# A change to a kernel

A Trainium2 kernel in raw Bass. Each change is traced through the code before it is run; then its result is given, and at the end why.

## The inputs

From the reference program:

~~~python
D_MODEL = 2048
BATCH = 1
SEQ = 256
DEPTH = 2
GRID_W = 64
N_MIXERS = 2
HEAD_DIM = 128
A_HEADS = 16
A_KV_HEADS = 4
ROPE_THETA = 10000.0
A_Q_BLOCK = 128
A_QKV_WIDTH = (A_HEADS + 2 * A_KV_HEADS) * HEAD_DIM
B_GROUPS = ((128, 1), (512, 4), (2048, 16))
B_HEADS_PER_GROUP = 8
B_Q_BLOCK = 64
B_WIDTH = len(B_GROUPS) * B_HEADS_PER_GROUP * HEAD_DIM
B_QKV_WIDTH = 3 * B_WIDTH
REL_BUCKETS = 32
REL_MAX_DISTANCE = 1024
D_FF = 5632
CONV_WIDTH = 3
EPS = 1e-6
NEG_INF = -1e30
N_A_LAYERS = (DEPTH + 1) // 2
N_B_LAYERS = DEPTH // 2
N_MIXERS_2 = 4
GROUP_WIDTH = D_MODEL // N_MIXERS_2
MIX_WIDTH = N_MIXERS_2 * GROUP_WIDTH
N_HEADS = GROUP_WIDTH // HEAD_DIM
Q_BLOCK = 128
RMS_EPS = 1e-6
NEG_INF_2 = -1e30
CMP_LEN = 32
CMP_STRIDE = 16
CMP_HIDDEN = HEAD_DIM
SEL_LEN = 64
SEL_TOPN = 16
WINDOW = 512
FORCED_BONUS = 1e6
MLA_Q_RANK = 384
MLA_KV_RANK = 128
MLA_NOPE = 128
MLA_ROPE = 64
MLA_V = 128
IN_WIDTH = sum(width for _, width in IN_SPLITS)
_drawn_inputs = setup_inputs
def setup_inputs(seed=0):
    out = dict(first_inputs(seed))
    for name, value in second_inputs(seed + 1).items():
        if name != "x":
            out[name + "_2"] = value
    return out
def setup_inputs(seed=0):
    import zlib
    import numpy as np
    out = dict(_drawn_inputs(seed))
    spreads = {}
    factors = {'a_q_gain': 8.0,
     'a_k_gain': 8.0,
     'mix_norm': 6.259,
     'conv_b': 3.063,
     'post_norm_g_2': 2.674,
     'nsa_cmp_pos_k_2': 55.004,
     'nsa_cmp_pos_v_2': 7.559,
     'mla_q_norm_g_2': 8.0,
     'mla_kv_norm_g_2': 8.0}
    for name, (base, spread) in spreads.items():
        noise = np.random.default_rng([zlib.crc32(name.encode()), seed]).standard_normal(out[name].shape)
        drawn = base * np.exp(spread * noise) if base else spread * noise
        out[name] = jnp.asarray(drawn.astype(out[name].dtype))
    for name, factor in factors.items():
        out[name] = (out[name] * factor).astype(out[name].dtype)
    return out
~~~

## The kernel

This version passes the check below. Parts that the changes do not touch are left out, as marked.

~~~python
from contextlib import ExitStack
import concourse.bass as bass
import numpy as np
from concourse import mybir
F32 = mybir.dt.float32
F32R = mybir.dt.float32r
ALU = mybir.AluOpType
ACT = mybir.ActivationFunctionType
AX_X = mybir.AxisListType.X
P = 128
TB = 2
S = TB * P
D = 2048
KT = D // P
FF = 5632
FFC = FF // P
EPS = 1e-6
# ... lines 18 to 24 left out
H2 = 4
# ... lines 26 to 31 left out
GAIN_MIX, GAIN_FFN, GAIN_PRE, GAIN_END = 0, 2 * KT, 4 * KT, 6 * KT
class Item:
    def __init__(self, kind, c0, width, chunk=None):
        self.kind, self.c0, self.width, self.chunk = kind, c0, width, chunk
# ... lines 36 to 50 left out
CHUNKS = 34
M0, R0, F0, O0 = 18, 30, 46, 66
# ... lines 53 to 64 left out
def weight_units(w):
    units = []
    def rows(m, k0, nk, c0, nc_):
# ... lines 68 to 95 left out
    for layer in range(2):
# ... lines 97 to 107 left out
def make_core(nc, w, ctx):
# ... lines 109 to 111 left out
    c.u0 = 0
    c.stages = 0
    c.sems = ExitStack()
    def sb(name, shape, dt=F32):
        return ctx.enter_context(nc.sbuf_tensor(name, shape, dt))
    c.psum = ctx.enter_context(nc.psum_tensor("bank", [P, 8, 512], F32))
    c.bank = [c.psum[:, i, :] for i in range(8)]
# ... lines 119 to 130 left out
    c.ident = sb("ident", [P, P])
    c.bcol = sb("bias_columns", [P, 2, CHUNKS])
    c.gain = sb("gain", [P, 7 * KT])
    c.eps = sb("eps", [P, 1])
    c.conv_all = sb("conv", [P, 2 * 4 * 2 * FFC])
    c.conv = [c.conv_all[:, i * 8 * FFC:(i + 1) * 8 * FFC].rearrange("p (a k) -> p a k", a=4) for i in range(2)]
    c.small = [sb(f"small{i}", [P, 68]) for i in range(2)]
# ... lines 138 to 144 left out
    c.stored = ctx.enter_context(nc.semaphore("bias_stored"))
    c.w_used = ctx.enter_context(nc.semaphore("w_used"))
    c.ssq = sb("sum_squares", [P, 2, TB, 4])
    c.stat = sb("token_stat", [P, 6, TB])
    c.row = sb("token_row", [P, S])
    (c.x_taken, c.x_squared, c.x_scaled, c.x_turned, c.h_high, c.h_low, c.r_inverted, c.r_rooted, c.row_made, c.row_ready,
     c.b_own, c.o_squared, c.o_inverted, c.o_rooted, c.x_updated, c.x_whole) = (ctx.enter_context(nc.semaphore(n)) for n in (
         "x_taken", "x_squared", "x_scaled", "x_turned", "h_high", "h_low", "r_inverted", "r_rooted", "row_made", "row_ready",
         "boundary_own", "o_squared", "o_inverted", "o_rooted", "x_updated", "x_whole"))
    c.boundaries, c.own_links = [], 0
# ... lines 155 to 196 left out
def wide_low(c, pe, u, banks, k0):
    pe.wait_ge(c.w_low, u + 1)
    wl = split_view(c, u)[1]
    for i in range(2):
        for k in range(8):
            ins = pe.matmul(banks[:, i, 0:S], wl[:, k, i * P:(i + 1) * P], c.hh[:, k0 + k, :],
                            start=False, stop=k0 + k == KT - 1, skip_group_check=True)
    return ins
class Chain:
    def __init__(self, eng, sem):
        self.eng, self.sem, self.n = eng, sem, 0
    def link(self, ins):
# ... lines 209 to 215 stand in the diff
    def sb(name, shape, dt=F32):
        return st.enter_context(c.nc.sbuf_tensor(tag + name, shape, dt))
# ... lines 218 to 224 stand in the diff
        sems.append(c.sems.enter_context(c.nc.semaphore(tag + name)))
        return sems[-1]
    st.callback(end)
    return st, sb, sem
# ... lines 229 to 237 left out
class Boundary:
    def __init__(self, c, gain_col, late, kind="add"):
        self.c, self.gain_col, self.late, self.kind = c, gain_col, late, kind
        self.n = len(c.boundaries)
        self.taken0, self.squared0, self.inverted0 = (sum(v) for v in zip((0, 0, 0), *[b.totals() for b in c.boundaries]))
        c.boundaries.append(self)
        self.unit = [None] * 4
        self.fg, self.gp, self.o, self.waste = [None] * 4, [None] * 4, None, None
    def totals(self):
        return (0 if self.kind == "load" else 8, 16 if self.kind == "final" else 8, 2 if self.kind == "final" else 1)
    def bank(self, g, t):
        return self.c.bank[SUM_BANK[g] + t]
    def cols(self, t, g):
        return self.c.x[:, t, g * 512:(g + 1) * 512]
    def link(self, dve, ins):
        c = self.c
        c.own_links += 1
        ins.then_inc(c.b_own, 1)
        dve.wait_ge(c.b_own, c.own_links)
    def take(self, dve, g):
        c = self.c
        dve.wait_ge(c.w_used, self.unit[g] + 1)
        for t in range(TB):
            dve.tensor_tensor(self.cols(t, g), self.bank(g, t), self.cols(t, g), ALU.add).then_inc(c.x_taken, 1)
    def take_gained(self, dve, g):
        c = self.c
        dve.wait_ge(c.w_used, self.unit[g] + 1)
        for t in range(TB):
            dve.tensor_tensor(self.o[:, t, g * 512:(g + 1) * 512], self.bank(g, t), self.gp[g], ALU.mult).then_inc(c.x_taken, 1)
    def square_sums(self, act, g):
        c = self.c
# ... lines 269 to 274 stand in the diff
            dve.scalar_tensor_tensor(out=self.cols(t, g), in0=self.o[:, t, g * 512:(g + 1) * 512], scalar=c.stat[:, 5, t:t + 1],
                                     in1=self.cols(t, g), op0=ALU.mult, op1=ALU.add).then_inc(c.x_updated, 1)
    def square_early(self, act, g):
        c = self.c
        act.wait_ge(c.x_taken, self.taken0 + 2 * (g + 1))
        if g:
            act.wait_ge(c.x_squared, self.squared0 + 2 * g)
        for t in range(TB):
            act.activation(self.waste[t], self.cols(t, g), ACT.Square, accum_out=c.ssq[:, 1, t, g:g + 1]).then_inc(c.x_squared, 1)
    def scale(self, dve, g):
        c = self.c
        dve.wait_ge(c.x_turned, 4 * self.n + g + 1)
        dve.wait_ge(c.x_squared, self.squared0 + self.squares_early(g))
        for t in range(TB):
            dve.tensor_tensor(self.cols(t, g), self.cols(t, g), self.fg[g], ALU.mult).then_inc(c.x_scaled, 1)
    def squares_early(self, g):
        return 2 * (g + 1)
    def turn(self, pe, g):
        c = self.c
# ... lines 294 to 311 stand in the diff
        for k in range(4):
            kt = 4 * g + k
            ins = act.activation(c.hh[:, kt, :], self.bank(g, k // 2)[:, k % 2 * S:(k % 2 + 1) * S], ACT.Copy,
# ... lines 315 to 345 left out
    def sums(self, dve, i):
        c = self.c
        q = c.ssq[:, i, :, :]
        self.link(dve, dve.tensor_tensor(q[:, :, 0:2], q[:, :, 0:2], q[:, :, 2:4], ALU.add))
        self.link(dve, dve.tensor_tensor(q[:, :, 0], q[:, :, 0], q[:, :, 1], ALU.add))
        return q[:, :, 0]
    def invert(self, dve, total, factor, out):
        c = self.c
        self.link(dve, dve.tensor_scalar(c.stat[:, 0, :], total, factor, EPS, ALU.mult, ALU.add))
        return dve.reciprocal(out, c.stat[:, 0, :])
# ... lines 356 to 361 left out
        after, ahead = self.sums(dve, 0), self.sums(dve, 1)
# ... lines 363 to 384 left out
    def take_row(self, act):
        c = self.c
        act.wait_ge(c.row_made, self.rows() + 1)
        act.activation(c.row[:, :], c.bank[0][:, 0:S], ACT.Copy).then_inc(c.row_ready, 1)
    def rows(self):
        return sum(b.kind != "load" for b in self.c.boundaries[0:self.n])
    def await_row(self, eng):
        eng.wait_ge(self.c.row_ready, self.rows() + 1)
    def enter_pe(self, pe, s):
        if self.kind == "post":
# ... lines 395 to 402 left out
            self.turn(pe, 3)
        elif s == (5 if self.kind == "final" else 3):
            self.make_row(pe)
# ... lines 406 to 413 stand in the diff
                self.high(act, 2)
                self.square(act, 0)
                self.square(act, 1)
# ... lines 417 to 425 left out
        if self.kind == "final":
# ... lines 427 to 437 left out
            elif s == 5:
# ... lines 439 to 441 left out
                for t in range(TB):
                    act.activation(c.x[:, t, :], c.x[:, t, :], ACT.Copy, scale=c.stat[:, 5, t:t + 1]).then_inc(c.x_whole, 1)
# ... lines 444 to 448 left out
            self.root(act)
        if s == 3:
            self.take_row(act)
# ... lines 452 to 459 stand in the diff
                self.update(dve, 2)
                self.low(dve, 1)
                self.update(dve, 3)
# ... lines 463 to 470 left out
            self.low(dve, 3)
        if self.kind == "final" and s in (1, 2):
            self.scale(dve, 2 * s - 2)
# ... lines 474 to 488 stand in the diff
        self.c, self.consts, self.scratch = c, consts, scratch
        self.small_rows = c.spare[0:68, 0:2 * P].rearrange("k (i p) -> k i p", i=2)
        self.conv_rows = c.spare[0:2 * FFC, 256:256 + 8 * P].rearrange("k (i a p) -> k i a p", i=2, a=4)
# ... lines 492 to 494 left out
        self.rows = c.spare[0:B_HEADS, 3072:3072 + B_GROUPS * 2 * S].rearrange("h (g n) -> h g n", g=B_GROUPS)
        self.loaded, self.filled, self.turned, self.taken = (
            sem(n) for n in ("tables_loaded", "tables_filled", "tables_turned", "tables_taken"))
    def load(self, sp):
        c, n = self.c, 0
        for i in range(2):
            for dst, src in ((self.small_rows[0:32, i, :], c.w["nsa_cmp_pos_k_2"][i]),
# ... lines 502 to 505 left out
                sp.dma_start(dst, src).then_inc(self.loaded, 16)
# ... lines 507 to 513 left out
        for layer in range(2):
# ... lines 515 to 526 left out
        c, bank = self.c, self.c.bank[7]
# ... lines 528 to 546 left out
    def take(self, dve, k):
        c, bank = self.c, self.c.bank[7]
        dve.wait_ge(self.turned, k + 1)
        if k == 0:
            for i in range(2):
                dve.tensor_copy(c.small[i][:, :], bank[:, i * P:i * P + 68])
            rows = bank[:, 2 * P:2 * P + 2 * CHUNKS].rearrange("p (l k) -> p l k", l=2)
# ... lines 554 to 568 left out
        ins = pe.transpose(bank[0:wd, at:at + n], piece, c.ident[0:n, 0:n])
# ... lines 570 to 578 left out
    def __init__(self, wait=0, lag=2):
        self.wait, self.lag = wait, lag
        self.before, self.scalar, self.vector, self.jobs = None, {}, {}, {}
def qkv_product(c, consts, n_groups, per_group, take, loads, make_side):
    st, sb, sem = stage(c)
    u0 = c.u0
    n = n_groups * per_group
    bound = Boundary(c, GAIN_MIX, (), "load")
    with st:
        gain_rows = sb("gain_rows", [7 * KT, P])
        g_loaded, g_turned, g_taken = (sem(x) for x in ("gains_loaded", "gains_turned", "gains_taken"))
        taken = sem("taken")
        side = make_side(sb, sem, taken, bound)
        own, turned, cleared = (sem(x) for x in ("own", "turned", "cleared"))
        jobs = [(g, job) for g in range(n_groups) for job in side.jobs.get(g, ())]
# ... lines 594 to 596 left out
        block = st.enter_context(c.nc.Block())
# ... lines 598 to 606 left out
        def _(sp):
            x = c.w["x"][0].rearrange("(t p) d -> p t d", p=P)
            def load_group(g):
                sp.dma_start(c.x[:, :, g * 512:(g + 1) * 512], x[:, :, g * 512:(g + 1) * 512]).then_inc(c.x_loaded[g], 16)
            sp.dma_start(c.ident[:, :], consts["ident"]).then_inc(g_loaded, 16)
            for name, at in (("mix_norm", GAIN_MIX), ("ffn_norm", GAIN_FFN), ("pre_norm_g_2", GAIN_PRE)):
                sp.dma_start(gain_rows[at:at + 2 * KT, :],
                             c.w[name].rearrange("l (k p) -> (l k) p", p=P)).then_inc(g_loaded, 16)
            sp.dma_start(gain_rows[GAIN_END:GAIN_END + KT, :],
                         c.w["final_norm"].rearrange("(k p) -> k p", p=P)).then_inc(g_loaded, 16)
            load_group(0)
            load_unit(c, sp, 0)
            load_group(1)
            load_unit(c, sp, 1)
            load_group(2)
            load_group(3)
            for u in range(2, RAW):
                load_unit(c, sp, u)
            preload(c, sp, loads)
            for j in range(n):
                load_unit(c, sp, u0 + j + RAW)
        @block.scalar
        def _(act):
# ... lines 630 to 659 left out
        def _(dve):
# ... lines 661 to 692 left out
        def _(pe):
# ... lines 694 to 728 left out
def out_product(c, per_group, bound=None):
    st, sb, sem = stage(c)
    u0 = c.u0
    n = 4 * per_group
    if bound:
        bound.unit = [u0 + (g + 1) * per_group - 1 for g in range(4)]
    with st:
        block = st.enter_context(c.nc.Block())
# ... lines 737 to 740 left out
        def _(sp):
            load_steps(c, sp, n)
        @block.scalar
        def _(act):
            split_high(c, act, u0 + 1)
            for j in range(n):
                if bound and group_before(j, 1) is not None:
                    bound.high(act, group_before(j, 1))
                if bound and group_before(j, 2) is not None:
                    bound.square(act, group_before(j, 2))
                if j < n - 1:
                    split_high(c, act, u0 + j + AHEAD)
        @block.vector
        def _(dve):
            def take(g):
                dve.wait_ge(c.w_used, u0 + (g + 1) * per_group)
                for t in range(TB):
                    cols = c.x[:, t, g * 512:(g + 1) * 512]
                    dve.tensor_tensor(cols, c.bank[SUM_BANK[g] + t], cols, ALU.add)
            split_low(c, dve, u0 + 1)
            for j in range(n):
                g = group_before(j, 0)
                if g is not None:
                    if bound:
                        bound.take(dve, g)
                    else:
                        take(g)
                if j < n - 1:
                    split_low(c, dve, u0 + j + AHEAD)
                if bound and group_before(j, 1) is not None:
                    bound.low(dve, group_before(j, 1))
            if not bound:
                take(3)
        @block.tensor
        def _(pe):
            for g in range(4):
                for q in range(per_group):
                    j = g * per_group + q
                    if bound and group_before(j, 1) is not None:
                        bound.turn(pe, group_before(j, 1))
                    u = u0 + j
                    pe.wait_ge(c.w_low, u + 1)
                    wh, wl = split_view(c, u)
                    for t in range(TB):
                        for k in range(4):
                            kt = 4 * q + k
                            ins = three(pe, c.bank[SUM_BANK[g] + t][:, :], c.yh[:, kt, t * P:(t + 1) * P],
                                        c.yl[:, kt, t * P:(t + 1) * P], wh[:, k, :], wl[:, k, :],
                                        q == 0 and k == 0, q == per_group - 1 and k == 3)
                    ins.then_inc(c.w_used, 1)
    c.u0 += n
def ffn(c, layer, enter, leave, scratch=None):
    st, sb, sem = stage(c)
    with st:
# ... lines 795 to 797 left out
        copied, added, summed, centred, conv, silu, gated, rounded, lowered, own, taken = (sem(x) for x in (
            "copied", "added", "summed", "centred", "conv", "silu", "gated", "rounded", "lowered", "own", "taken"))
        block = st.enter_context(c.nc.Block())
# ... lines 801 to 805 left out
        end = u
# ... lines 807 to 815 left out
        u0, _, slabs, _ = parts[-1]
        leave.unit = [u0 + 4 * slabs + final_unit(slabs, g, True) for g in range(4)]
        leave.waste = [v[:, 0, 2 * t:2 * t + 2, :].rearrange("p a n -> p (a n)") for t in range(TB)]
        @block.sync
        def _(sp):
            for u0, s0, slabs, _ in parts:
                for j in range(6 * slabs):
                    load_unit(c, sp, u0 + j + RAW)
        @block.scalar
        def _(act):
# ... lines 826 to 845 left out
            def leave_scalar(act, j):
                final = leave.kind == "final"
# ... lines 848 to 878 left out
        def _(dve):
# ... lines 880 to 947 left out
        def _(pe):
# ... lines 949 to 984 left out
    c.u0 = u
def turn_stage(c, jobs):
    st, sb, sem = stage(c)
    with st:
        turned, taken = sem("turned"), sem("taken")
        block = st.enter_context(c.nc.Block())
        @block.tensor
        def _(pe):
            for j, job in enumerate(jobs):
                if j >= 8:
                    pe.wait_ge(taken, j - 7)
                transpose_job(c, pe, job, c.bank[j % 8]).then_inc(turned, 1)
        @block.scalar
        def _(act):
            for j, job in enumerate(jobs):
                act.wait_ge(turned, j + 1)
                take_job(act, job, c.bank[j % 8]).then_inc(taken, 1)
def head_pieces(p, t_cols, heads):
    return [p[:, t, t_cols + h * P:t_cols + (h + 1) * P] for h in heads for t in range(TB)]
def attention(c, units, joint=False, make_tables=None):
    st, sb, sem = stage(c)
# ... lines 1006 to 1009 left out
    with st:
        prob = sb("prob", [P, 2, ns, TB, S])
        prob_t = sb("prob_t", [P, 2, ns, TB, S])
# ... lines 1013 to 1017 left out
        scored, masked, exped, weighted, turned, copied, valued, gated, rounded, lowered, joined, own = (sem(x) for x in (
# ... lines 1019 to 1021 left out
        block = st.enter_context(c.nc.Block())
        if tables:
            @block.sync
            def _(sp):
                tables.load(sp)
                tables.store(sp)
# ... lines 1028 to 1034 left out
        def _(pe):
# ... lines 1036 to 1158 left out
        def _(act):
            def exps(n):
                b = n % 2
                for s, seg in enumerate(units[n]["segs"]):
# ... lines 1163 to 1167 left out
                    for qb in range(TB):
                        pr = prob[:, b, s, qb, 0:seg["keys"]]
                        ins = act.activation(pr, pr, ACT.Exp, bias=neg[:, b, r, qb:qb + 1],
                                             accum_out=tot[:, b, s, qb:qb + 1])
# ... lines 1172 to 1192 left out
def mixer_a(c, consts, scratch, leave):
    nh = A_HEADS + A_KV
    with ExitStack() as outer:
# ... lines 1196 to 1198 left out
        gains = rb("rope_gain", [P, 2, P])
# ... lines 1200 to 1206 left out
        def make_side(sb, sem, taken, bound):
# ... lines 1208 to 1211 left out
            stat = sb("stat", [P, 2, TB, 6, 4])
            summed, rooted = sem("summed"), sem("rooted")
# ... lines 1214 to 1223 left out
            def rms(g):
                def work(act):
                    act.wait_ge(taken, 2 * (g + 1))
                    for t in range(TB):
                        for h in range(4):
                            a0 = (4 * g + h) * P
                            act.activation(square[:, :], qkv[:, t, a0:a0 + P], ACT.Square,
                                           accum_out=stat[:, 0, t, g, h:h + 1]).then_inc(summed, 1)
# ... lines 1232 to 1235 left out
            def rotation(g):
# ... lines 1237 to 1251 left out
                def add(chain, t):
# ... lines 1253 to 1274 left out
        def unit(h):
# ... lines 1276 to 1282 left out
class MixerB:
# ... lines 1284 to 1287 left out
        self.bias, self.prob, self.prob_t = sb("bias", [P, TB, 512]), sb("prob", [P, TB, 512]), sb("prob_t", [P, 1024])
# ... lines 1289 to 1292 left out
    def run(self, enter, leave):
        c = self.c
        self.enter, self.leave, self.u0 = enter, leave, c.u0
        leave.unit = [self.u0 + B_STEPS + 12 + 3 * g + 2 for g in range(4)]
        st, _, sem = stage(c)
        with st:
            (self.halved, self.taken, self.placed, self.biased, self.scored, self.masked, self.exped) = (
                sem(x) for x in ("halved", "taken", "placed", "biased", "scored", "masked", "exped"))
            (self.weighted, self.turned, self.copied, self.valued, self.gated, self.rounded, self.lowered) = (
                sem(x) for x in ("weighted", "turned", "copied", "valued", "gated", "rounded", "lowered"))
            self.own, self.added, self.roots_made, self.roots_taken = (
                sem(x) for x in ("own", "added", "roots_made", "roots_taken"))
            block = st.enter_context(c.nc.Block())
            @block.sync
            def _(sp):
                self.sync(sp)
            @block.scalar
            def _(act):
                self.scalar(act)
            @block.vector
            def _(dve):
                self.vector(dve)
            @block.tensor
            def _(pe):
                self.tensor(pe)
# ... lines 1318 to 1348 left out
    def sync(self, sp):
        c = self.c
        sp.wait_ge(c.skewed, 16 * B_GROUPS * B_HEADS)
        for s in range(B_STEPS + 24):
            for n in ([0] if s == 0 else [n for n in range(1, B_HEADS) if self.score_at(n - 1) + 1 == s]):
                if n:
                    sp.wait_ge(self.masked, n)
                for qb in range(TB):
                    for g in range(B_GROUPS):
                        at = (g * B_HEADS + n) * SKEW + S - 1
                        if g == 0:
                            src = bass.AP(self.scratch[1].tensor, at - qb, [[2 * S - 1, P], [1, S]])
                            dst = self.bias[:, qb, 0:S]
                        else:
                            src = bass.AP(self.scratch[1].tensor, at, [[2 * S, P], [1, P]])
                            dst = self.bias[:, qb, (g + 1) * P:(g + 2) * P]
                        sp.dma_start(dst, src).then_inc(self.biased, 16)
            load_unit(c, sp, self.u0 + s + RAW)
        sp.wait_ge(self.biased, 16 * 6 * B_HEADS)
    def tensor(self, pe):
        for s in range(B_STEPS + 24):
            self.enter.enter_pe(pe, s)
            self.pe_roots(pe, s)
            self.pe_heads(pe, s)
            if s < B_STEPS:
                self.pe_project(pe, s)
            else:
                self.pe_out(pe, s)
# ... lines 1377 to 1386 left out
        g, kind = m % 9 // 3, m % 3
# ... lines 1388 to 1472 left out
    def scalar(self, act):
        c = self.c
        split_high(c, act, self.u0 + 1)
        for s in range(B_STEPS + 24):
            m = self.slab_before(s)
            if m is not None and m % 3 < 2:
                bank = 4 + 2 * (m % 2)
                act.wait_ge(c.w_used, self.u0 + s)
                if m >= 2:
                    act.wait_ge(self.placed, m - 1)
                act.activation(self.ordered(m, self.tmp[:, m % 2, :, :]), c.psum[:, bank:bank + 2, S:2 * S],
                               ACT.Copy).then_inc(self.halved, 1)
            self.enter.enter_act(act, s)
            if self.group_before(s, 1) is not None:
                self.leave.high(act, self.group_before(s, 1))
            if self.group_before(s, 2) is not None:
                self.leave.square(act, self.group_before(s, 2))
            if s < B_STEPS + 23:
                split_high(c, act, self.u0 + s + AHEAD)
            self.act_heads(act, s)
# ... lines 1493 to 1508 left out
    def vector(self, dve):
        c = self.c
        chain = Chain(dve, self.own)
        self.enter.enter_dve(dve, 0)
        split_low(c, dve, self.u0 + 1)
        for s in range(B_STEPS + 24):
            if s:
                self.enter.enter_dve(dve, s)
            self.dve_weights(dve, chain, s)
            m = self.slab_before(s)
            if m is not None:
                self.dve_evict(dve, s, m)
            if s == 6:
                dve.wait_ge(self.roots_made, 1)
                dve.tensor_copy(self.split_root[:, :], c.bank[1][:, 0:TB]).then_inc(self.roots_taken, 1)
            self.dve_outputs(dve, s)
            self.dve_scores(dve, chain, s)
            self.dve_sums(dve, s)
            if s < B_STEPS + 23:
                split_low(c, dve, self.u0 + s + AHEAD)
            if self.group_before(s, 1) is not None:
                self.leave.low(dve, self.group_before(s, 1))
    def dve_evict(self, dve, s, m):
        c = self.c
        g, kind = m % 9 // 3, m % 3
        bank, slot = 4 + 2 * (m % 2), self.slot(m)
# ... lines 1535 to 1602 left out
        before = self.out_step(s - 1)
# ... lines 1604 to 1615 left out
def broadcast_row(sp, dst, row, sem):
    sp.dma_start(dst, row.unsqueeze(0).broadcast_to([P, row.shape[0]])).then_inc(sem, 16)
class Head:
    def __init__(self, kind, head, first, last, score, value, mask, score_at, turn_at, weight=None):
        self.kind, self.head, self.first, self.last = kind, head, first, last
# ... lines 1621 to 1629 left out
class Hybrid:
# ... lines 1631 to 1636 left out
        self.stage = sb("stage", [P, TB, 640])
        self.tmp = sb("tmp", [P, 2, 2, S])
        self.prob, self.prob_t, self.a = sb("prob", [P, 2, 384]), sb("prob_t", [P, 2, 384]), sb("a", [P, 2, 384])
# ... lines 1640 to 1647 left out
        self.stat = sb("stat", [P, 3, TB, 2])
# ... lines 1649 to 1725 left out
    def gate_of(self, head):
        return self.gate[head // H2 % 2][:, head % H2, :]
    def chunk_of(self, head):
        return OUT_ORDER[head // H2] * H2 + head % H2
    def gains(self):
# ... lines 1731 to 1774 stand in the diff
        for n, it in enumerate(HYBRID_ITEMS):
            if self.first[n] + it.units == s:
                return n
        return None
    def sync(self, sp):
        c, w, layer = self.c, self.c.w, self.layer
        parked = self.parked_x.rearrange("(t p) d -> p t d", p=P)
        small = [(self.tab[:, :, :, :], self.consts["rope"]), (self.cmask[:, :, :, :], self.consts["cmask"]),
# ... lines 1783 to 1785 left out
                 (self.fb[:, :], w["fox_forget_bias_2"][layer].unsqueeze(0).broadcast_to([P, H2])),
                 (self.w2[:, 0, :], w["nsa_cmp_w2_k_2"][layer]), (self.w2[:, 1, :], w["nsa_cmp_w2_v_2"][layer])]
        self.n_tables = len(small)
        for s in range(O0 + KT):
# ... lines 1790 to 1792 left out
            if s == 1:
                for dst, src in small:
                    sp.dma_start(dst, src).then_inc(self.tables_in, 16)
# ... lines 1796 to 1813 left out
            if s == 18:
                sp.wait_ge(self.product, 2)
                for k in range(3):
                    src = w["mla_w_uq_2"][layer][k * P:(k + 1) * P, :].rearrange("p (h n) -> p h n", h=H2)
                    flat = self.w_uq[k][:, H2 * P:H2 * P + H2 * 64].rearrange("p (h n) -> p h n", h=H2)
                    turned = self.w_uq[k][:, H2 * P + H2 * 64:2 * H2 * P].rearrange("p (h n) -> p h n", h=H2)
                    for dst, cols in ((self.w_uq[k][:, 0:H2 * P].rearrange("p (h n) -> p h n", h=H2), slice(0, P)),
                                      (flat, slice(P, P + 64)), (turned[:, :, 0:32], slice(P + 32, P + 64)),
                                      (turned[:, :, 32:64], slice(P, P + 32))):
                        sp.dma_start(dst, src[:, :, cols]).then_inc(self.mla_in, 16)
                sp.dma_start(self.w_ukv, w["mla_w_ukv_2"][layer]).then_inc(self.mla_in, 16)
            if s == O0 + 2:
                sp.wait_ge(self.placed, 2 * len(self.chans))
                for g in range(4):
                    broadcast_row(sp, self.leave.gp[g], w["post_norm_g_2"][layer, g * 512:(g + 1) * 512], self.gains_in)
            if s == O0 + 7:
# ... lines 1830 to 1835 stand in the diff
            self.enter.enter_pe(pe, s)
            self.pe_heads(pe, s)
            self.pe_jobs(pe, s)
            self.pe_compress(pe, s)
            if s < O0:
                self.pe_project(pe, s)
            else:
                self.pe_out(pe, s - O0)
    def pe_project(self, pe, s):
# ... lines 1845 to 1850 left out
        if n == 0:
            self.enter.await_chunks(pe, 4 * q)
        first = 4 + 2 * (n % 2)
        if it.kind == "chan":
            wide_high(c, pe, u, c.psum[:, first:first + 2, :], 8 * q)
            wide_low(c, pe, u, c.psum[:, first:first + 2, :], 8 * q).then_inc(c.w_used, 1)
# ... lines 1857 to 1887 left out
    def pe_heads(self, pe, s):
# ... lines 1889 to 1923 left out
        for it in self.heads:
            if it.score_at == s:
                taken, placed, turned = self.inputs_of(it)
# ... lines 1927 to 1951 left out
    def pe_jobs(self, pe, s):
        c, bank = self.c, self.c.bank[3]
# ... lines 1954 to 2014 left out
        if M0 + 19 <= s < M0 + 21:
            t = s - M0 - 19
            begin(15 + t)
            pe.matmul(bank[:, :], self.lat_t[:, 3, t * P:(t + 1) * P],
                      self.w_ukv.rearrange("p (h n) -> p h n", h=H2)[:, :, P:2 * P],
                      start=True, stop=True).then_inc(self.jobs, 1)
        if s == F0 + 10:
            begin(17)
            pe.wait_ge(self.rotated, 5)
            pe.matmul(bank[0:H2, 0:S], self.f[:, 2, 1, :], self.strict[:, P:3 * P], start=True, stop=False,
                      skip_group_check=True)
            pe.matmul(bank[0:H2, 0:P], self.f[:, 2, 0, :], self.strict[:, 0:P], start=False, stop=True,
                      skip_group_check=True).then_inc(self.jobs, 1)
        self.n_jobs = 18
# ... lines 2029 to 2034 stand in the diff
            chan = n is not None and HYBRID_ITEMS[n].kind == "chan"
            if chan:
                self.act_halves(act, s, n)
            self.enter.enter_act(act, s)
            if s < O0 + KT - 1:
                split_high(c, act, self.u0 + s + AHEAD)
            self.act_jobs(act, s)
            if chan:
                self.act_place(act, n)
            self.act_heads(act, s)
            self.act_other(act, s)
    def act_halves(self, act, s, n):
        c = self.c
        bank = 4 + 2 * (n % 2)
        act.wait_ge(c.w_used, self.u0 + s)
        i = self.chans.index(n)
        if i >= 2:
            act.wait_ge(self.placed, 2 * (i - 1))
        act.activation(self.tmp[:, n % 2, :, :], c.psum[:, bank:bank + 2, S:2 * S], ACT.Copy).then_inc(self.halved, 1)
# ... lines 2054 to 2065 left out
        c, bank = self.c, self.c.bank[3]
# ... lines 2067 to 2099 left out
    def act_heads(self, act, s):
# ... lines 2101 to 2109 left out
        for it in self.heads:
            b = it.n % 2
            if it.score_at == s and it.kind != "stick":
                act.wait_ge(self.masked, it.n + 1)
                for qb in range(TB):
                    at, nk = it.span(qb)
                    pr = self.prob[:, b, at:at + nk]
                    ins = act.activation(pr, pr, ACT.Exp, bias=self.neg[:, b, qb:qb + 1],
                                         accum_out=self.tot[:, b, qb:qb + 1])
# ... lines 2119 to 2123 left out
            if it.kind == "stick" and it.score_at + 1 == s:
                act.activation(self.a[:, b, :], self.a[:, b, :], ACT.Ln, bias=1.0).then_inc(self.logged, 1)
            if it.kind == "stick" and it.score_at + 2 == s:
                act.wait_ge(self.summed, it.head - 2 * H2 + 1)
                act.activation(self.prob[:, b, :], self.prob[:, b, :], ACT.Exp).then_inc(self.powered, 1)
        for it in self.heads:
            if it.last and it.value_at == s:
                act.wait_ge(self.gated, it.head + 1)
                act.activation(c.yh[:, self.chunk_of(it.head), :], self.out[:, it.head % 2, :],
                               ACT.Copy).then_inc(self.rounded, 1)
    def act_other(self, act, s):
        c = self.c
        if s in (13, 17):
            i = (s - 13) // 4
            act.wait_ge(self.product, i + 1)
            act.activation(self.hid[:, i, :], c.bank[1 + i][:, 0:N_CMP], ACT.Silu).then_inc(self.hidden, 1)
        if s == 15:
            act.wait_ge(self.taken, 2 * 4)
            act.activation(self.branch[:, :, :], self.va[:, :, 512:524], ACT.Sigmoid).then_inc(self.sigmoid, 1)
# ... lines 2143 to 2148 stand in the diff
        if s == F0 + 8:
            act.wait_ge(self.sized, 1)
            self.act_chain.link(act.activation(self.f[:, 1, :, :], self.f[:, 1, :, :], ACT.Exp))
            act.activation(self.f[:, 1, :, :], self.f[:, 1, :, :], ACT.Ln, bias=1.0).then_inc(self.f_logged, 1)
# ... lines 2153 to 2158 left out
    def destination(self, n):
        if HYBRID_ITEMS[n].kind == "tok":
            buffer, at = {0: (self.stage, 0), 2: (self.va, 0), 3: (self.va, 262), 6: (self.stage, 0), 7: (self.stage, 288),
# ... lines 2162 to 2172 left out
        chain = Chain(dve, self.own)
# ... lines 2174 to 2194 left out
        bank = 4 + 2 * (n % 2)
# ... lines 2196 to 2290 left out
    def dve_other(self, dve, chain, s):
        c, bank = self.c, self.c.bank[3]
# ... lines 2293 to 2356 left out
        if s == F0 + 9:
            dve.wait_ge(self.f_logged, 1)
            chain.link(dve.tensor_scalar(self.f[:, 0, :, :], self.f[:, 0, :, :], -1.0, 0.0, ALU.mult, ALU.max))
            dve.tensor_tensor(self.f[:, 2, :, :], self.f[:, 0, :, :], self.f[:, 1, :, :], ALU.add).then_inc(self.rotated, 1)
    def rotation(self, heads, width):
        return self.scratch[:, 0:heads * width].rearrange("p (h d) -> p h d", d=width)
def scoped(c, outer, tag):
    def sb(name, shape, dt=F32):
        return outer.enter_context(c.nc.sbuf_tensor(f"{tag}_{name}", shape, dt))
    return sb
def rotate(chain, x3, tab, t, heads, width, part, done=None):
# ... lines 2368 to 2370 left out
        ins = dve.tensor_tensor(part[:, 0:heads, o:o + hw], x3[:, :, q:q + hw],
                                tab[:, 1, t, o:o + hw].unsqueeze(1).broadcast_to([P, heads, hw]), ALU.mult)
    chain.link(ins)
    chain.link(dve.tensor_tensor(x3, x3, tab[:, 0, t, 0:width].unsqueeze(1).broadcast_to([P, heads, width]), ALU.mult))
    ins = dve.tensor_tensor(x3, x3, part[:, 0:heads, 0:width], ALU.add)
    if done is None:
# ... lines 2377 to 2435 stand in the diff
        after_a, after_b = [], []
        def leave_a():
            after_a.append(Boundary(c, GAIN_FFN, [3]))
            return after_a[0]
        def leave_b():
            after_b.append(Boundary(c, GAIN_FFN + KT, [3]))
            return after_b[0]
        mixer_a(c, consts, scratch, leave_a)
        to_b = Boundary(c, GAIN_MIX + KT, [3])
        ffn(c, 0, after_a[0], to_b, scratch)
        with ExitStack() as outer:
            MixerB(c, scratch, scoped(c, outer, "b")).run(to_b, leave_b())
        to_first = Boundary(c, GAIN_PRE, [3], "final")
        ffn(c, 1, after_b[0], to_first)
# ... lines 2450 to 2459 stand in the diff
    q = np.arange(S)[:, None]
    k = np.arange(S)[None, :]
    def tiled(m):
# ... lines 2463 to 2474 left out
    rows, cols = tables(t // 64, 32), tables(t % 64, 32)
# ... lines 2476 to 2499 left out
def kernel(**inputs):
# ... lines 2501 to 2507 left out
    for name, a in constants().items():
        arrays[f"const_{name}"] = a
        consts[name] = nc.dram_tensor(f"const_{name}", a.shape, F32, kind="ExternalInput").ap()
# ... lines 2511 to 2516 left out
~~~

## The check

Each version is built for the chip and then run in the instruction-level simulator with its race detector on. The run must end, and the outputs must be finite and agree with the reference within bounds. A version can fail by a data race, a semaphore race, a deadlock, NaN or inf, wrong values, a read of memory that it has not written, or a refusal by the build. The simulator fills memory that was never written with NaN and refuses most reads of bytes that still belong to an earlier tile. The race detector takes semaphore waits and drains, with what follows from them, as order. Queue order serves between TensorE's matmuls and transposes, except in the row-tile case below; on another engine it does not order a compute instruction's write after an earlier compute instruction's read, whatever the distance. It also counts as data races, when nothing orders them, two engines on one PSUM bank and 32-partition quadrant, reads included; two matmuls from different row tiles of one tiling mode into one bank and quadrant; and two Pool instructions in which different Q7 cores both read or both write the same 16 partitions, the cores being counted from each operand's start partition. A wait on an engine's compute instruction covers its earlier compute instructions. Most reads of SBUF or PSUM bytes last written under another tensor's name are refused, padding included.

## Change 1, to the kernel above

~~~diff
--- before.py
+++ after.py
@@ -209,7 +209,7 @@
         self.n += 1
         ins.then_inc(self.sem, 1)
         self.eng.wait_ge(self.sem, self.n)
-def stage(c):
+def stage(c, keep=False):
     st = ExitStack()
     c.stages += 1
     tag = f"st{c.stages}_"
@@ -218,7 +218,7 @@
     before, c.sems = c.sems, ExitStack()
     sems = []
     def end():
-        for s in sems:
+        for s in () if keep else sems:
             c.nc.gpsimd.sem_clear(s)
         before.close()
     def sem(name):
@@ -269,6 +269,40 @@
         act.wait_ge(c.x_taken, self.taken0 + 2 * (g + 1))
         for t in range(TB):
             act.activation(self.bank(g, t), self.bank(g, t), ACT.Square, accum_out=c.ssq[:, 1, t, g:g + 1]).then_inc(c.o_squared, 1)
+    def last_squares_act(self, act):
+        c = self.c
+        act.wait_ge(c.w_used, self.unit[3] + 1)
+        for t in range(TB):
+            act.activation(c.y[:, t * 512:(t + 1) * 512], self.bank(3, t), ACT.Square,
+                           accum_out=c.ssq[:, 1, t, 3:4]).then_inc(c.o_squared, 1)
+    def early_sums(self, dve):
+        c = self.c
+        q = c.ssq[:, 1, :, :]
+        dve.wait_ge(c.o_squared, 8 * self.leaves() + 6)
+        self.link(dve, dve.tensor_tensor(q[:, :, 0], q[:, :, 0], q[:, :, 1], ALU.add))
+        self.link(dve, dve.tensor_tensor(q[:, :, 0], q[:, :, 0], q[:, :, 2], ALU.add))
+        self.link(dve, dve.tensor_scalar(c.stat[:, 0, :], q[:, :, 0], 1.0 / D, EPS, ALU.mult, ALU.add))
+    def invert_all(self, dve):
+        c = self.c
+        dve.wait_ge(c.o_squared, 8 * self.leaves() + 8)
+        self.link(dve, dve.scalar_tensor_tensor(out=c.stat[:, 0, :], in0=c.ssq[:, 1, :, 3], scalar=1.0 / D, in1=c.stat[:, 0, :],
+                                                op0=ALU.mult, op1=ALU.add))
+        dve.reciprocal(c.stat[:, 2, :], c.stat[:, 0, :]).then_inc(c.o_inverted, 1)
+    def close_dve(self, dve):
+        self.early_sums(dve)
+        dve.wait_ge(self.c.w_used, self.unit[3] + 1)
+        for t in range(TB):
+            dve.tensor_tensor(self.o[:, t, 3 * 512:4 * 512], self.bank(3, t), self.gp[3], ALU.mult).then_inc(self.c.x_taken, 1)
+        self.invert_all(dve)
+        dve.wait_ge(self.c.o_rooted, self.leaves() + 1)
+        dve.wait_ge(self.restored, 16)
+    def close_act(self, act):
+        c = self.c
+        self.last_squares_act(act)
+        act.wait_ge(c.o_inverted, self.leaves() + 1)
+        act.activation(c.stat[:, 5, :], c.stat[:, 2, :], ACT.Sqrt).then_inc(c.o_rooted, 1)
+    def leaves(self):
+        return sum(b.kind in ("post", "end") for b in self.c.boundaries[0:self.n])
     def update(self, dve, g):
         c = self.c
         for t in range(TB):
@@ -294,18 +328,21 @@
         if self.kind == "load":
             pe.wait_ge(c.x_loaded[g], 16)
         elif self.kind == "post":
-            pe.wait_ge(c.x_updated, 8 * self.posts() + 2 * (g + 1))
+            pe.wait_ge(c.o_squared, 8 * self.leaves() + 2 * (g + 1))
+            for t in range(TB):
+                pe.wait_ge(c.x_updated, 8 * self.leaves() + 2 * g + t + 1)
+                for k in range(4):
+                    ins = pe.transpose(self.bank(g, k // 2)[:, k % 2 * S + t * P:k % 2 * S + (t + 1) * P],
+                                       c.x[:, t, (4 * g + k) * P:(4 * g + k + 1) * P], c.ident[:, :])
+            ins.then_inc(c.x_turned, 1)
+            return
         else:
             pe.wait_ge(c.x_taken, self.taken0 + 2 * (g + 1))
-        if self.kind == "post":
-            pe.wait_ge(c.o_squared, 8 * self.posts() + 2 * (g + 1))
         for k in range(4):
             for t in range(TB):
                 ins = pe.transpose(self.bank(g, k // 2)[:, k % 2 * S + t * P:k % 2 * S + (t + 1) * P],
                                    c.x[:, t, (4 * g + k) * P:(4 * g + k + 1) * P], c.ident[:, :])
         ins.then_inc(c.x_turned, 1)
-    def posts(self):
-        return sum(b.kind in ("post", "end") for b in self.c.boundaries[0:self.n])
     def high(self, act, g):
         c = self.c
         act.wait_ge(c.x_turned, 4 * self.n + g + 1)
@@ -406,8 +443,6 @@
     def enter_act(self, act, s):
         if self.kind == "post":
             if s == 0:
-                self.square_sums(act, 3)
-                self.root_sums(act)
                 self.high(act, 0)
                 self.high(act, 1)
             elif s == 1:
@@ -452,8 +487,7 @@
     def enter_dve(self, dve, s):
         if self.kind == "post":
             if s == 0:
-                self.take_gained(dve, 3)
-                self.invert_sums(dve)
+                self.close_dve(dve)
                 self.update(dve, 0)
                 self.update(dve, 1)
                 self.low(dve, 0)
@@ -474,15 +508,6 @@
             self.scale(dve, 2 * s - 1)
         if s == (4 if self.kind == "final" else 2):
             self.stats(dve)
-    def invert_sums(self, dve):
-        c = self.c
-        dve.wait_ge(c.o_squared, 8 * (self.posts() + 1))
-        self.invert(dve, self.sums(dve, 1), 1.0 / D, c.stat[:, 2, :]).then_inc(c.o_inverted, 1)
-        dve.wait_ge(c.o_rooted, self.posts() + 1)
-    def root_sums(self, act):
-        c = self.c
-        act.wait_ge(c.o_inverted, self.posts() + 1)
-        act.activation(c.stat[:, 5, :], c.stat[:, 2, :], ACT.Sqrt).then_inc(c.o_rooted, 1)
 class Tables:
     STEPS = 6
     def __init__(self, c, consts, scratch, sem):
@@ -1731,44 +1756,66 @@
         flat = self.stage[:, :, :].rearrange("p t n -> p (t n)")
         tmp = self.tmp[:, :, :, :].rearrange("p a b n -> p (a b n)")
         return [flat[:, 0:512], flat[:, 512:1024], tmp[:, 0:512], tmp[:, 512:1024]]
-    def run(self, layer, enter, leave):
-        c = self.c
-        self.layer, self.enter, self.leave = layer, enter, leave
-        self.u0, self.small = c.u0, c.small[layer]
-        leave.unit = [self.u0 + O0 + j for j in (6, 7, 14, 15)]
-        leave.gp, leave.o = self.gains(), self.o
-        enter.o = self.o
-        if enter.kind == "final":
-            enter.fg = self.gains()
-            enter.waste = [self.prob_t[:, :, :].rearrange("p b n -> p (b n)")[:, 0:512], self.prob[:, :, :].rearrange("p b n -> p (b n)")[:, 0:512]]
-        st, _, sem = stage(c)
+    def use(self, layer):
+        self.layer, self.enter, self.leave = layer, self.ends[layer], self.ends[layer + 1]
+        self.u0, self.small = self.c.u0 + layer * (O0 + KT), self.c.small[layer]
+        sems = self.layer_sems[layer]
+        (self.parked, self.restored, self.tables_in, self.w1_in0, self.w1_in1, self.mla_in, self.row_in0) = sems[0:7]
+        (self.row_in1, self.gains_in, self.final_in, self.halved, self.added, self.ranked, self.placed) = sems[7:14]
+        (self.taken, self.own, self.act_own, self.jobs, self.jobs_taken, self.scored, self.masked) = sems[14:21]
+        (self.exped, self.logged, self.summed, self.powered, self.weighted, self.turned, self.copied) = sems[21:28]
+        (self.valued, self.gated, self.rounded, self.lowered, self.blocks, self.hidden, self.product) = sems[28:35]
+        (self.sigmoid, self.rotated, self.inverted, self.rooted, self.sized, self.f_logged) = sems[35:41]
+    def run(self, ends, out):
+        c = self.c
+        self.ends = ends
+        ends[0].fg = self.gains()
+        ends[0].waste = [self.prob_t[:, :, :].rearrange("p b n -> p (b n)")[:, 0:512], self.prob[:, :, :].rearrange("p b n -> p (b n)")[:, 0:512]]
+        st, _, sem = stage(c, keep=True)
+        names = ("parked", "restored", "tables_in", "w1_in0", "w1_in1", "mla_in", "row_in0",
+                 "row_in1", "gains_in", "final_in", "halved", "added", "ranked", "placed",
+                 "taken", "own", "act_own", "jobs", "jobs_taken", "scored", "masked",
+                 "exped", "logged", "summed", "powered", "weighted", "turned", "copied",
+                 "valued", "gated", "rounded", "lowered", "blocks", "hidden", "product",
+                 "sigmoid", "rotated", "inverted", "rooted", "sized", "f_logged")
         with st:
-            (self.parked, self.restored, self.tables_in, self.w1_in0, self.w1_in1, self.mla_in, self.row_in0) = (
-                sem(x) for x in ("parked", "restored", "tables_in", "w1_in0", "w1_in1", "mla_in", "row_in0"))
-            (self.row_in1, self.gains_in, self.final_in, self.halved, self.added, self.ranked, self.placed) = (
-                sem(x) for x in ("row_in1", "gains_in", "final_in", "halved", "added", "ranked", "placed"))
-            (self.taken, self.own, self.act_own, self.jobs, self.jobs_taken, self.scored, self.masked) = (
-                sem(x) for x in ("taken", "own", "act_own", "jobs", "jobs_taken", "scored", "masked"))
-            (self.exped, self.logged, self.summed, self.powered, self.weighted, self.turned, self.copied) = (
-                sem(x) for x in ("exped", "logged", "summed", "powered", "weighted", "turned", "copied"))
-            (self.valued, self.gated, self.rounded, self.lowered, self.blocks, self.hidden, self.product) = (
-                sem(x) for x in ("valued", "gated", "rounded", "lowered", "blocks", "hidden", "product"))
-            (self.sigmoid, self.rotated, self.inverted, self.rooted, self.sized, self.f_logged) = (
-                sem(x) for x in ("sigmoid", "rotated", "inverted", "rooted", "sized", "f_logged"))
+            self.layer_sems = [[sem(f"{x}{layer}") for x in names] for layer in range(2)]
+            stored = sem("stored")
+            for layer in range(2):
+                self.use(layer)
+                self.leave.unit = [self.u0 + O0 + j for j in (6, 7, 14, 15)]
+                self.leave.gp, self.leave.o, self.leave.restored = self.gains(), self.o, self.restored
             block = st.enter_context(c.nc.Block())
             @block.sync
             def _(sp):
-                self.sync(sp)
+                for layer in range(2):
+                    self.use(layer)
+                    self.sync(sp)
+                rows = out[0].rearrange("(t p) d -> p t d", p=P)
+                for g in range(4):
+                    sp.wait_ge(c.x_updated, 8 * ends[2].leaves() + 2 * (g + 1))
+                    sp.dma_start(rows[:, :, g * 512:(g + 1) * 512], c.x[:, :, g * 512:(g + 1) * 512]).then_inc(stored, 16)
+                sp.wait_ge(stored, 64)
             @block.scalar
             def _(act):
-                self.scalar(act)
+                for layer in range(2):
+                    self.use(layer)
+                    self.scalar(act)
+                ends[2].close_act(act)
             @block.vector
             def _(dve):
-                self.vector(dve)
+                for layer in range(2):
+                    self.use(layer)
+                    self.vector(dve)
+                ends[2].close_dve(dve)
+                for g in range(4):
+                    ends[2].update(dve, g)
             @block.tensor
             def _(pe):
-                self.tensor(pe)
-        c.u0 += O0 + KT
+                for layer in range(2):
+                    self.use(layer)
+                    self.tensor(pe)
+        c.u0 += 2 * (O0 + KT)
     def item_at(self, s):
         return self.first.index(s) if s in self.first else None
     def item_before(self, s):
@@ -1830,6 +1877,7 @@
                 sp.wait_ge(self.scored, len(self.heads))
                 sp.dma_start(c.x[:, :, :], parked).then_inc(self.restored, 16)
         sp.wait_ge(self.restored, 16)
+        sp.wait_ge(self.lowered, 4 * H2)
     def tensor(self, pe):
         c = self.c
         for s in range(O0 + KT):
@@ -2029,6 +2077,8 @@
     def scalar(self, act):
         c = self.c
         self.act_chain = Chain(act, self.act_own)
+        if self.enter.kind == "post":
+            self.enter.close_act(act)
         split_high(c, act, self.u0 + 1)
         for s in range(O0 + KT):
             n = self.item_before(s)
@@ -2143,6 +2193,8 @@
         for g in range(3):
             if s == O0 + (8, 9, 15)[g]:
                 self.leave.square_sums(act, g)
+        if s == O0 + KT - 1:
+            act.activation(c.stat[:, 5, 0:1], c.eps[:, 0:1], ACT.Sqrt)
         if s == M0 + 8:
             act.wait_ge(self.inverted, 1)
             act.activation(self.stat[:, 0, :, :], self.stat[:, 2, :, :], ACT.Sqrt).then_inc(self.rooted, 1)
@@ -2377,59 +2429,6 @@
         chain.link(ins)
     else:
         ins.then_inc(done, 1)
-def post_stage(c, layer, o):
-    st, sb, sem = stage(c)
-    with st:
-        g = sb("post_gain", [P, D])
-        sq = sb("post_sq", [P, D])
-        stat = sb("post_stat", [P, 4, TB])
-        loaded, squared, inverted, rooted, own = (sem(x) for x in ("loaded", "squared", "inverted", "rooted", "own"))
-        block = st.enter_context(c.nc.Block())
-        @block.sync
-        def _(sp):
-            broadcast_row(sp, g[:, :], c.w["post_norm_g_2"][layer], loaded)
-        @block.scalar
-        def _(act):
-            for t in range(TB):
-                if t:
-                    act.wait_ge(squared, t)
-                act.activation(sq[:, :], o[:, t, :], ACT.Square, accum_out=stat[:, 0, t:t + 1]).then_inc(squared, 1)
-            act.wait_ge(inverted, 1)
-            act.activation(stat[:, 3, :], stat[:, 2, :], ACT.Sqrt).then_inc(rooted, 1)
-        @block.vector
-        def _(dve):
-            chain = Chain(dve, own)
-            dve.wait_ge(squared, 2)
-            chain.link(dve.tensor_scalar(stat[:, 1, :], stat[:, 0, :], 1.0 / D, EPS, ALU.mult, ALU.add))
-            dve.reciprocal(stat[:, 2, :], stat[:, 1, :]).then_inc(inverted, 1)
-            dve.wait_ge(rooted, 1)
-            dve.wait_ge(loaded, 16)
-            for t in range(TB):
-                chain.link(dve.scalar_tensor_tensor(out=o[:, t, :], in0=o[:, t, :], scalar=stat[:, 3, t:t + 1],
-                                                    in1=g[:, :], op0=ALU.mult, op1=ALU.mult))
-                dve.tensor_tensor(c.x[:, t, :], c.x[:, t, :], o[:, t, :], ALU.add)
-def end_stage(c, bound, out):
-    st, sb, sem = stage(c)
-    with st:
-        stored = sem("stored")
-        block = st.enter_context(c.nc.Block())
-        rows = out[0].rearrange("(t p) d -> p t d", p=P)
-        @block.sync
-        def _(sp):
-            for g in range(4):
-                sp.wait_ge(c.x_updated, 8 * bound.posts() + 2 * (g + 1))
-                sp.dma_start(rows[:, :, g * 512:(g + 1) * 512], c.x[:, :, g * 512:(g + 1) * 512]).then_inc(stored, 16)
-            sp.wait_ge(stored, 64)
-        @block.scalar
-        def _(act):
-            bound.square_sums(act, 3)
-            bound.root_sums(act)
-        @block.vector
-        def _(dve):
-            bound.take_gained(dve, 3)
-            bound.invert_sums(dve)
-            for g in range(4):
-                bound.update(dve, g)
 def build(nc, w, consts, scratch, out):
     with ExitStack() as ctx:
         c = make_core(nc, w, ctx)
@@ -2450,10 +2449,8 @@
         with ExitStack() as outer:
             hybrid = Hybrid(c, consts, scratch[2], scoped(c, outer, "hy"))
             to_second = Boundary(c, GAIN_PRE + KT, [], "post")
-            hybrid.run(0, to_first, to_second)
             to_end = Boundary(c, None, [], "end")
-            hybrid.run(1, to_second, to_end)
-            end_stage(c, to_end, out)
+            hybrid.run((to_first, to_second, to_end), out)
         c.sems.close()
 def constants():
     f = np.float32
~~~

### Trace

1. Hunks in order.
- `stage(c, keep=False)`: with `keep`, the end callback clears nothing.
- `Boundary`: new `last_squares_act`, `early_sums`, `invert_all`, `close_dve`, `close_act`, `leaves`. They touch PSUM `bank(3, t)`, `self.o`, `self.gp[3]`, `c.y`, `c.ssq[:,1]`, `c.stat` rows 0, 2, 5, and semaphores `w_used`, `o_squared`, `x_taken`, `o_inverted`, `o_rooted`, `b_own`, `restored`.
- `turn`: the post kind waits per token block on `x_updated`; loop order is t, then k.
- `enter_act` and `enter_dve`: the post s == 0 work moves to `close_act` and `close_dve`.
- `invert_sums`, `root_sums` and `posts` are removed.
- `Hybrid.run`: both layers in one block, with 82 layer semaphores plus `stored`, and the final update and store inside it.
- `sync`: an added wait on `lowered`. `scalar`: calls `close_act` for the post kind. `act_other`: a dummy Sqrt into `c.stat[:, 5, 0:1]`.
- `post_stage` and `end_stage` are removed; `build` calls `run` once.

2. `keep=True`. Does a missing clear leave stale counts? The list `names` has 41 entries, made as `f"{x}{layer}"`, so each layer has its own set starting from zero, and `use(layer)` rebinds them. `run` is called once and only `c.sems.close()` follows it. The 83 semaphores must live beside the core set within the 256 on the core, of which some are reserved; the printed core list holds a few tens. The full total cannot be formed, but nothing printed reaches the limit.

3. `use` and the closures. Every engine function calls `self.use(layer)` before its layer body, so the binding is right whenever the function is run. `self.u0 = c.u0 + layer * (O0 + KT)` = c.u0 + 82 for layer 1, and `c.u0 += 2 * (O0 + KT)` comes after the block. `leave.unit` for layer 0 is u0 + 66 + (6, 7, 14, 15), so `unit[3]` is u0 + 81, the last unit of the layer. That count agrees.

4. Counts on `o_squared`. For layer 0's leave, kind "post", `leaves()` counts earlier post or end boundaries: 0. `act_other` runs `square_sums(act, g)` for g = 0, 1, 2, two increments each: 6. `early_sums` waits for 8*0 + 6, which is met. `last_squares_act` adds two: 8. `invert_all` waits for 8. For "end", `leaves()` is 1, so the waits are 14 and 16. No deadlock arises from these counts.

5. Arithmetic. `early_sums` forms q0+q1+q2, then the total/D + EPS in `stat[:,0]`; `invert_all` adds q3/D, then takes the reciprocal into row 2; ACT takes its Sqrt into row 5. That is 1/sqrt(mean + eps). Each dependent step goes through `self.link`, which waits on `b_own`; the reciprocal comes after a linked instruction. The values are right.

6. `last_squares_act` against `close_dve`, layer 0's leave. The removed path was serial: `take_gained(dve, 3)` incremented `x_taken`, and `square_sums(act, 3)` began with `act.wait_ge(c.x_taken, self.taken0 + 2 * (g + 1))`, so ACT read `bank(3, t)` after DVE had read it. The new ACT code is:
`act.wait_ge(c.w_used, self.unit[3] + 1)` followed by `act.activation(c.y[...], self.bank(3, t), ACT.Square, ...)`.
The new DVE code is `early_sums`, then `dve.wait_ge(self.c.w_used, self.unit[3] + 1)` and `dve.tensor_tensor(self.o[...], self.bank(3, t), self.gp[3], ALU.mult)`.
Both touch the physical banks `SUM_BANK[3] + 0` and `+ 1`, all 128 partitions. Is either ordered after the other?

7. Following each possible order. ACT to DVE: before its tensor_tensor, DVE waits on `o_squared >= 6`, which group 2's squares meet, on its own `b_own`, and on `w_used`. The increments to 7 and 8 come from the last squares, and DVE waits for 8 only in `invert_all`, after both bank reads. DVE to ACT: ACT waits only on `w_used`; the `x_taken` increments from DVE's group 3 are not awaited in `last_squares_act`, and `o_inverted` is awaited after the squares. So t = 0 has ACT and DVE both released by the same matmul's increment, reading the same bank; t = 1 likewise.

8. Is a read against a read a fault? The Trainium skill's PSUM page says two different engines on one bank and quadrant at once raise `PSUM_COLLISION`, ScalarE read with VectorE read included, and that colliding reads mostly return wrong data. The check counts it as a data race. Could the different operands rescue it? `o` and `c.y` are separate outputs, but the shared input bank is what counts. No line closes this. In time the two also coincide: both are released at `w_used` = u0 + 82, each reads 512 columns of bank t = 0, then of bank t = 1. The early sums can finish ahead, since groups 0 to 2 are squared by step O0 + 15 while the last out unit is still in flight.

9. `turn` for the post kind. PE writes bank(g) after `o_squared >= 8*leaves + 2(g+1)` and `x_updated >= 8*leaves + 2g + t + 1`. The update for g = 0 follows DVE's bank reads and, through `o_rooted`, ACT's squares. Group 3's transposes need 8 on `o_squared`. This place is ordered.

10. The dummy Sqrt writes `stat[:, 5, 0:1]`, and `close_act` writes row 5 again. Between them ACT's later squares reach DVE by `o_squared` 8 and come back by `o_inverted`, and a wait on an engine's compute instruction covers its earlier compute instructions. Ordered.

11. `c.y` as the Square's waste: its declaration and the `yh`/`yl` layout are in left-out lines, so neither width nor overlap can be settled. At that point `w_used` for the last unit is awaited, so PE is done with the layer's outputs.

12. Residual table reuse. Layer 1's `sync` starts after `restored` 16 and `lowered` 4*H2 = 16, but DMAs into `tab` and `cmask` come at s == 1 behind left-out unit pacing; not decided here. The `restored` wait before `update` in `close_dve` covers the reload of `c.x`, and the final stores wait on `x_updated`.

13. Ranking. Steps 6 to 8 give a collision on every schedule the semaphores allow, met first at the end of hybrid layer 0 and again in the "end" boundary. The other places close or rest on unseen lines. The forecast is a race report on `bank(3, 0)`, ACT's Square against DVE's gain multiply.

Verdict before the run: it fails with a data race (chance of passing: 4 in 100).

### Result

The version failed with a data race.

~~~text
PsumBankConflict: PSUM bank conflict (core 0): Activation READ(bank) and the earlier DVE READ(bank) both use PSUM bank 2, partitions 0-31, and nothing orders them: the earlier instruction is DVE instruction #1937 and engine Activation is only synchronized with DVE instructions through #1933.
Prior Instruction I-22208 : DVE TensorTensor wait:S[w_used]>=482 out=[dt.float32@hy_o_19650_set+1536:[[4096, 128], [1, 512]]] in=[dt.float32@bank_set+1024:[[4096, 128], [1, 512]], dt.float32@hy_tmp_set+512:[[1024, 128], [1, 512]]] op=AluOpType.mult  update:S[x_taken]++1
Current Instruction I-20719 : ACT Activation wait:S[w_used]>=482 out=[dt.float32@y_55_set:[[8192, 128], [1, 512]], dt.float32@sum_squares_set+11:[[16, 128], [1, 1]]] in=[dt.float32@bank_set+1024:[[4096, 128], [1, 512]], 0, 1, 0] func=ActivationFunctionType.Square  update:S[o_squared]++1
~~~

## Trying a fix

Steps 6 to 8 found this fault. Bank 2 is `bank(3, 0)`: DVE #1937 is the gain multiply, I-20719 is ACT's Square, and both wait only on `w_used` >= 482. ACT knows DVE through #1933, so `last_squares_act` must wait on `x_taken`, for each t.

~~~diff
--- before.py
+++ after.py
@@ -274,4 +274,5 @@
         act.wait_ge(c.w_used, self.unit[3] + 1)
         for t in range(TB):
+            act.wait_ge(c.x_taken, self.taken0 + 7 + t)
             act.activation(c.y[:, t * 512:(t + 1) * 512], self.bank(3, t), ACT.Square,
                            accum_out=c.ssq[:, 1, t, 3:4]).then_inc(c.o_squared, 1)
~~~

Groups 0 to 2 give six increments of `x_taken`, so `taken0 + 7 + t` is exactly the multiply of block t, in both leaves. Each Square then follows DVE's read of its bank. No cycle arises: the multiplies need only six squares, issued earlier on ACT. DVE's second multiply may overlap ACT's first Square, but on another bank. The remaining risk is a fault in left-out lines, hidden until now by this one, since the two layers share one block. Chance of passing: 77 in 100.

The patched version passed the check.

The run confirms that waiting on `x_taken` per block orders the pair; the patched version was not run on a chip. The patch cures the fault and gives up the overlap of the two reads of one bank; through the multiply, ACT's last Squares now also wait for DVE's early sums. Corrections: "wait only on `w_used`" omits DVE's earlier waits on `o_squared` and `b_own`; "must" is too strong, since DVE could wait on ACT instead. The count of six takes rested on left-out lines.

## Why change 1 failed

The deciding rule is in the Trainium skill's PSUM page: ScalarE and VectorE reads of one bank and quadrant at once raise `PSUM_COLLISION`, and colliding reads mostly return wrong data. A wait on the producing matmul orders each reader after the write, but not the readers with each other. In the passing kernel `square_sums(act, 3)` first waited for `taken0 + 8` on `x_taken`. A chip is exposed too whenever the reads overlap; not run.

The trace in hindsight. The forecast was right, and steps 6 to 8 decided it. One sentence is false as worded: step 13's "a collision on every schedule the semaphores allow". The semaphores leave the two reads unordered, so they also allow a schedule on which one engine finishes first and nothing overlaps; the race detector reports the missing order. The claim in step 8 that the two reads coincide in time is a guess, likely but not shown. The few tens of core semaphores in step 2, the layout of `c.y` in step 11 and table reuse in step 12 rested on left-out lines. The patched version passed with those parts unchanged, which settles these doubts for the simulator only. Which layer the reported pair belongs to is not printed; step 13's first hybrid layer is likely.

To carry over. When a change removes a wait between two engines that use one PSUM bank and 32-partition quadrant, check that their accesses are still ordered by another path, because two reads collide too.
